# A change to a kernel

A Trainium2 kernel in Tile for eight cores. Each change is traced through the code before it is run; then its result is given, and at the end why.

## The inputs

From the reference program:

~~~python
D_MODEL = 1024
BATCH = 1
SEQ = 256
DEPTH = 2
N_HEADS = 8
HEAD_DIM = 64
QK_WIDTH = 2 * N_HEADS * HEAD_DIM
V_WIDTH = N_HEADS * 2 * HEAD_DIM
Q_BLOCK = 128
ATTN_SCALE = HEAD_DIM ** -0.5
CONV_WIDTH = 31
D_FF = 3584
N_EXPERTS = 8
TOP_K = 2
PLE_DIM = 256
N_EVEN = (DEPTH + 1) // 2
N_ODD = DEPTH // 2
NORM_EPS = 1e-6
LN_EPS = 1e-5
kernel_name = 'hybrid_diffattn_conformer_moe_ple'
~~~

The reference program's inputs, by name, type and shape, before any split over the cores:

~~~text
x: bfloat16 [1, 256, 1024]
p: bfloat16 [2, 1, 256, 256]
mix_norm_g: bfloat16 [2, 1024]
ffn_norm_g: bfloat16 [2, 1024]
attn_w_qkv: bfloat16 [1, 1024, 3072]
attn_w_o: bfloat16 [1, 1024, 1024]
attn_g_q: bfloat16 [1, 2, 64]
attn_g_k: bfloat16 [1, 2, 64]
attn_lam_q1: bfloat16 [1, 64]
attn_lam_k1: bfloat16 [1, 64]
attn_lam_q2: bfloat16 [1, 64]
attn_lam_k2: bfloat16 [1, 64]
attn_g_sub: bfloat16 [1, 128]
conv_w_pw1: bfloat16 [1, 1024, 2048]
conv_b_pw1: bfloat16 [1, 2048]
conv_w_dw: bfloat16 [1, 31, 1024]
conv_b_dw: bfloat16 [1, 1024]
conv_ln_g: bfloat16 [1, 1024]
conv_ln_b: bfloat16 [1, 1024]
conv_w_pw2: bfloat16 [1, 1024, 1024]
conv_b_pw2: bfloat16 [1, 1024]
ffn_w_gate: bfloat16 [1, 1024, 3584]
ffn_w_up: bfloat16 [1, 1024, 3584]
ffn_w_down: bfloat16 [1, 3584, 1024]
moe_w_router: bfloat16 [1, 1024, 8]
moe_b_router: bfloat16 [1, 8]
moe_w_gate: bfloat16 [1, 8, 1024, 3584]
moe_w_up: bfloat16 [1, 8, 1024, 3584]
moe_w_down: bfloat16 [1, 8, 3584, 1024]
ple_w_proj: bfloat16 [2, 256, 1024]
ple_norm_g: bfloat16 [2, 1024]
ple_gate_norm_g: bfloat16 [2, 1024]
ple_w_gate: bfloat16 [2, 1024, 1024]
~~~

## The kernel

This version passes the check below. Parts that the changes do not touch are left out, as marked.

~~~python
from concourse import mybir
import concourse.bass as bass
from concourse import dve_ops
C8 = ("core_a", "core_b", "hbm")
BF = mybir.dt.bfloat16
HF = mybir.dt.float16
I32 = mybir.dt.int32
U32 = mybir.dt.uint32
F32 = mybir.dt.float32
AF = mybir.ActivationFunctionType
OP = mybir.AluOpType
AX = mybir.AxisListType
GROUPS = [list(range(8))]
def input_shard_spec():
    return {
        "p": (None, None, C8, None),
        "conv_w_dw": (None, None, C8),
        "conv_b_dw": (None, C8),
# ... lines 19 to 26 left out
def kernel(tc, ins, outs):
    nc = tc.nc
    V, A, P, T, S = nc.vector, nc.scalar, nc.gpsimd, nc.tensor, nc.sync
    def dep(inst, on):
        tc.add_manual_dep(
            inst.ins, on.ins.name,
            mybir.DependencyInfo(mybir.DependencyClass.Sync, mybir.DependencyReason.DATA),
            reason="load after send",
# ... lines 35 to 41 stand in the diff
        YB = [ybp.tile([128, 512], F32, name=f"yb{i}") for i in range(4)]
        pid = S.partition_id()
# ... lines 44 to 65 stand in the diff
        S.dma_start(out=wo[:], in_=ins["attn_w_o"][0])
        x0 = sb.tile([128, 256], BF, name="x0")
        for j in range(4):
            S.dma_start(out=x0[32 * j:32 * j + 32, :], in_=ins["x"][0][bass.ds(pid * 32, 32), j * 256:(j + 1) * 256])
        g4_ = wk.tile([128, 2064], BF, name="g4", tag="ydst")
# ... lines 71 to 90 stand in the diff
            if gate_dep[0] is not None:
                dep(i, gate_dep[0])
        NB = 4
        W = []
        for i in range(NB):
            wg_ = sb.tile([128, 8 * 448 + 64], BF, name=f"wg{i}")
            wu_ = sb.tile([128, 8 * 448 + 64], BF, name=f"wu{i}")
            wd_ = sb.tile([128, 4, 1024], BF, name=f"wd{i}")
            P.memset(wg_[:, 3584:3648], 0.0)
            P.memset(wu_[:, 3584:3648], 0.0)
            P.memset(wd_[64:128, 3, :], 0.0)
            W.append((wg_, wu_, wd_))
        def load_ff(w, g, u, d, parts="gud"):
            wg, wu, wd = w
            if "g" in parts:
                load(wg[:, 0:3584].rearrange("p (k f) -> p k f", k=8), g.rearrange("(k p) f -> p k f", p=128))
            if "u" in parts:
                load(wu[:, 0:3584].rearrange("p (k f) -> p k f", k=8), u.rearrange("(k p) f -> p k f", p=128))
# ... lines 109 to 126 stand in the diff
                        pattern=[[-1, 128]], channel_multiplier=1)
        idh = sb.tile([128, 128], HF, name="idh")
        V.tensor_copy(out=idh[:], in_=ident[:])
        idf = sb.tile([128, 128], F32, name="idf")
        V.tensor_copy(out=idf[:], in_=ident[:])
        mask = sb.tile([128, 256], BF, name="mask")
        V.memset(mask[:], 0.0)
        P.affine_select(out=mask[:, 128:256], in_=mask[:, 128:256], compare_op=OP.is_ge, fill=-1e30, base=0,
                        pattern=[[-1, 128]], channel_multiplier=1)
        onesf = sb.tile([1, 128], F32, name="onesf")
        V.memset(onesf[:], 1.0)
        onesb = sb.tile([1, 128], BF, name="onesb")
# ... lines 139 to 144 stand in the diff
            t = sb.tile([n, 128], BF, name=nm)
            P.memset(t[:], 1.0)
            P.affine_select(out=t[:], in_=t[:], compare_op=OP.is_ge, fill=0.0, base=0, pattern=[[1, 128]],
                            channel_multiplier=-w)
            P.affine_select(out=t[:], in_=t[:], compare_op=OP.is_ge, fill=0.0, base=w - 1, pattern=[[-1, 128]],
                            channel_multiplier=w)
            return t
        iota = sb.tile([128, 513], HF, name="iota")
        P.iota(iota[:], pattern=[[1, 513]], base=0, channel_multiplier=0, allow_small_or_imprecise_dtypes=True)
        tri = sb.tile([128, 128], BF, name="tri")
        P.memset(tri[:], 1.0)
        P.affine_select(out=tri[:], in_=tri[:], compare_op=OP.is_gt, fill=0.0, base=0, pattern=[[1, 128]],
                        channel_multiplier=-1)
        ones = sb.tile([128, 128], BF, name="ones")
        P.memset(ones[:], 1.0)
# ... lines 160 to 162 left out
        V.tensor_reduce(out=e32[:], in_=idf[:].rearrange("p (j t) -> p t j", j=4), axis=AX.X, op=OP.add)
        m4 = sb.tile([128, 4, 32], F32, name="m4")
        V.tensor_scalar(out=m4[:], in0=e32[:].unsqueeze(1).to_broadcast([128, 4, 32]), scalar1=1.0 / 1024, scalar2=None, op0=OP.mult)
        e16 = sb.tile([128, 16], F32, name="e16")
        V.tensor_reduce(out=e16[:], in_=idf[:].rearrange("p (r t) -> p t r", r=8), axis=AX.X, op=OP.add)
        m8 = sb.tile([128, 8, 16], F32, name="m8")
        V.tensor_scalar(out=m8[:], in0=e16[:].unsqueeze(1).to_broadcast([128, 8, 16]), scalar1=1.0 / 1024, scalar2=None, op0=OP.mult)
        def sel(val, nm):
            t = sb.tile([128, 2, 32], BF, name=nm)
            V.memset(t[:], 0.0)
            for h in range(2):
                V.tensor_scalar(out=t[:, h, h * 16:(h + 1) * 16], in0=e16[:], scalar1=val, scalar2=None, op0=OP.mult)
            return t
        sel1 = sel(1.0, "sel1")
        selA = sel(16.0, "selA")
        def rsqrt(out, in_):
# ... lines 179 to 198 stand in the diff
            A.activation(out=junk[:], in_=x_all[:, b, :], func=AF.Square, accum_out=ss[:, b:b + 1])
        rs = wk.tile([128, 2], F32, name="rs")
# ... lines 201 to 218 stand in the diff
        A.activation(out=le[:], in_=ls[:], func=AF.Exp)
# ... lines 220 to 270 stand in the diff
            V.scalar_tensor_tensor(out=at[:, 0:n], in0=pe[:, 1, 0:n], scalar=rl[:, 1:2], in1=pe[:, 0, 0:n],
                                   op0=OP.mult, op1=OP.add)
            ap_ = ps([128, 2, 128], HF)
# ... lines 274 to 279 stand in the diff
        T.matmul(oTp[:, 128:256], lhsT=vv[:, 1, :], rhs=aT[:, 1, 128:256], start=False, stop=True)
        oT = sb.tile([128, 256], HF, name="oT")
        V.tensor_scalar(out=oT[:].rearrange("p (h s t) -> p s h t", h=2, s=8),
                        in0=oTp[:].rearrange("p (s h t) -> p s h t", s=8, h=2), scalar1=gs8[:, 0:1], scalar2=None, op0=OP.mult)
        osq = sb.tile([128, 256], BF, name="osq")
        A.activation(out=osq[:].rearrange("p (h s t) -> p s h t", h=2, s=8),
                     in_=oTp[:].rearrange("p (s h t) -> p s h t", s=8, h=2), func=AF.Square)
# ... lines 287 to 296 stand in the diff
                                                     rearrange="R (S t) h d -> S (R t) h d")
                gate_dep[0] = cc.last_trigger
                cc.wait_inc(cc.sems[0], inc, acquire=[dst[:]])
        def allgather(dst, src):
            with tc.collective(replica_groups=GROUPS, shared_outs=[dst[:]], sems=1) as cc:
                inc = cc.remote_dma_broadcast_einops(dst[:], src[:], remote_sem=cc.sems[0],
                                                     repeat="R (h t) d -> S (R t) h d", sizes={"h": 2})
                gate_dep[0] = cc.last_trigger
                cc.wait_inc(cc.sems[0], inc, acquire=[dst[:]])
        def reduce_q(ydst, s):
            xp = ps([128, 256])
            for j in range(4):
                for h in range(2):
                    T.matmul(xp[32 * j:32 * j + 32, :], lhsT=s[:, h, :], rhs=ydst[:, h, j * 256:(j + 1) * 256],
                             start=(h == 0), stop=(h == 1), tile_position=(0, 32 * j))
            return xp
        ysrc = wk.tile([128, 2, 1024], HF, name="ysrc", tag="ysrc")
        for h in range(2):
            for n in range(2):
                yp = ps([128, 512])
                T.matmul(yp[:], lhsT=oT[:, h * 128:(h + 1) * 128], rhs=wo[:, n * 512:(n + 1) * 512], start=True, stop=True)
                if n == 0:
# ... lines 319 to 334 stand in the diff
            T.matmul(gp_[:], lhsT=sel4[:], rhs=g4[:, 2 * i:2 * i + 2, :], start=True, stop=True)
            A.copy(out=gq[:, 2 * i:2 * i + 2, :], in_=gp_[:])
        lnp_ = ps([128, 2, 128])
# ... lines 338 to 343 stand in the diff
        def token_rstd(x):
            j_ = wk.tile([128, 256], BF, name="sqj")
            s1 = wk.tile([128, 1], F32, name="s1")
            A.activation(out=j_[:], in_=x[:], func=AF.Square, accum_out=s1[:])
            mp = ps([128, 1])
            T.matmul(mp[:], lhsT=m4[:].rearrange("p j t -> p (j t)"), rhs=s1[:], start=True, stop=True)
            r1 = wk.tile([128, 1], F32, name="r1")
            V.tensor_scalar(out=r1[:], in0=mp[:], scalar1=1e-6, scalar2=None, op0=OP.add)
            r2 = wk.tile([128, 1], F32, name="r2")
            rsqrt(r2[:], r1[:])
            return r2
        def ple_e(i):
            pp = ps([128, 2, 32], BF)
            for k in range(2):
                T.transpose(pp[:, k, :], p_own[:, i, k * 128:(k + 1) * 128], ident[0:32, 0:32])
            pT = wk.tile([128, 2, 32], BF, name="pT")
            V.tensor_copy(out=pT[:], in_=pp[:])
            ep = ps([128, 256])
            for j in range(4):
                for k in range(2):
                    T.matmul(ep[32 * j:32 * j + 32, :], lhsT=pT[:, k, :], rhs=wproj[:, i, k, j * 256:(j + 1) * 256],
                             start=(k == 0), stop=(k == 1), tile_position=(0, 32 * j))
            e_ = wk.tile([128, 256], F32, name="e_", tag="fa")
            V.tensor_scalar(out=e_[:], in0=ep[:], scalar1=1.0, scalar2=None, op0=OP.mult)
            r = token_rstd(e_)
            eh = sb.tile([128, 256], F32, name=f"eh{i}")
            V.scalar_tensor_tensor(out=eh[:], in0=e_[:], scalar=r[:, 0:1], in1=gq[:, PLE0 + i, :], op0=OP.mult, op1=OP.mult)
            V.tensor_scalar(out=eh[:], in0=eh[:], scalar1=0.5, scalar2=None, op0=OP.mult)
            return eh
        def normq(x, g, dt, r=None):
            r = r or token_rstd(x)
            h = wk.tile([128, 256], dt, name="hq" + str(dt)[-4:])
            V.scalar_tensor_tensor(out=h[:], in0=x[:], scalar=r[:, 0:1], in1=gq[:, g, :], op0=OP.mult, op1=OP.mult)
            return h
        def to_rows(h, dst, idn):
            for n in range(2):
                tp = ps([32, 512])
                for jj in range(2):
                    j = 2 * n + jj
                    T.matmul(tp[:, jj * 256:(jj + 1) * 256], lhsT=idn[:, 32 * j:32 * j + 32], rhs=h[:], start=True, stop=True)
                if n == 0:
                    V.tensor_copy(out=dst[:, 0:512], in_=tp[:])
                else:
                    A.copy(out=dst[:, 512:1024], in_=tp[:])
        def gather_T(src, dt, idn):
            hT = wk2.tile([128, 8, 256], dt, name="hT", tag="xs")
            for k2 in range(4):
                pt = ps([128, 2, 256], dt)
                for kk in range(2):
                    k = k2 * 2 + kk
                    for h in range(2):
                        T.transpose(pt[:, kk, h * 128:(h + 1) * 128], src[:, h, k * 128:(k + 1) * 128], idn[:])
                if k2 % 2 == 0:
                    V.tensor_copy(out=hT[:, k2 * 2:k2 * 2 + 2, :], in_=pt[:])
                else:
                    A.copy(out=hT[:, k2 * 2:k2 * 2 + 2, :], in_=pt[:])
            return hT
        h1s = wk.tile([32, 1024], HF, name="h1s", tag="hs")
        to_rows(normq(x1, FFN0, HF), h1s, idh)
# ... lines 403 to 409 stand in the diff
            wg, wu, wd = w
            act = wk2.tile([128, 4, 256], HF, name="act")
            for c, (f0, fn) in enumerate(FC):
                gp = ps([128, 256])
                up = ps([128, 256])
                for k in range(8):
                    T.matmul(gp[0:fn, :], lhsT=wg[:, k * 448 + f0:k * 448 + f0 + fn], rhs=hT[:, k, :], start=(k == 0), stop=(k == 7))
                for k in range(8):
                    T.matmul(up[0:fn, :], lhsT=wu[:, k * 448 + f0:k * 448 + f0 + fn], rhs=hT[:, k, :], start=(k == 0), stop=(k == 7))
                sl = wk2.tile([128, 256], F32, name="sl")
                A.activation(out=sl[0:fn, :], in_=gp[0:fn, :], func=AF.Silu)
                V.scalar_tensor_tensor(out=act[0:fn, c, :], in0=sl[0:fn, :], scalar=1.0 / 16, in1=up[0:fn, :],
                                       op0=OP.mult, op1=OP.mult)
            yp = YB
# ... lines 424 to 427 left out
                                 rhs=wd[0:fn, c, n * 512:(n + 1) * 512], start=(c == 0), stop=(c == 3))
            return yp
        def reduce_scatter(yp, dt, s):
            ysrc = wk.tile([128, 2, 1024], dt, name="ysrc", tag="ysrc")
            ydst = wk.tile([128, 2, 1024], dt, name="ydst", tag="ydst")
            for h in range(2):
                V.tensor_copy(out=ysrc[:, h, 0:512], in_=yp[h * 2][:])
# ... lines 435 to 442 stand in the diff
        xp = reduce_scatter(yp, HF, selA)
        load_e(1, "gu")
        x2 = wk.tile([128, 256], F32, name="x2", tag="xb")
        V.tensor_tensor(out=x2[:], in0=xp[:], in1=x1[:], op=OP.add)
        def q_matmul(xT, w):
            zp = ps([128, 256])
            for k in range(8):
# ... lines 450 to 453 left out
        def q_T(h, dt, idn):
            tp = ps([128, 2, 128], dt)
            for b in range(2):
                T.transpose(tp[:, b, :], h[:, b * 128:(b + 1) * 128], idn[:])
            xT = wk.tile([128, 4, 2, 32], dt, name="xT" + str(dt)[-4:])
            V.tensor_copy(out=xT[:].rearrange("p j b t -> p b j t"), in_=tp[:].rearrange("p b (j t) -> p b j t", j=4))
            return xT[:].rearrange("p j b t -> p (j b) t")
        def ple(i, x, w, eh, name, tag):
            zp = q_matmul(q_T(normq(x, GATE0 + i, HF), HF, idh), w)
            z = wk.tile([128, 256], F32, name="z", tag="fa")
            A.activation(out=z[:], in_=zp[:], func=AF.Tanh, scale=0.5)
            y = wk.tile([128, 256], F32, name=name, tag=tag)
            V.scalar_tensor_tensor(out=y[:], in0=z[:], scalar=1.0, in1=eh[:], op0=OP.add, op1=OP.mult)
            V.tensor_tensor(out=y[:], in0=y[:], in1=x[:], op=OP.add)
            return y
        x3 = ple(0, x2, gate0, eh0, "x3", "xa")
        h3s = wk.tile([32, 1024], HF, name="h3s", tag="hs")
        to_rows(normq(x3, MIX1, HF), h3s, idh)
        h3a = wk.tile([128, 2, 1024], HF, name="h3a", tag="ydst")
        allgather(h3a, h3s)
        load_e(1, "d")
        load_e(2, "gu")
        h3T = gather_T(h3a, HF, idh)
        dps = ps([128, 32], BF)
# ... lines 478 to 485 stand in the diff
        V.tensor_scalar(out=bgh[:], in0=vt[:, 11:12], scalar1=0.5, scalar2=None, op0=OP.mult)
        unat = sb.tile([128, 30 + 256], HF, name="unat")
        V.memset(unat[:, 0:30], 0.0)
        ap1 = ps([128, 256])
        gp1 = ps([128, 256])
        for j, pp in ((1, gp1), (0, ap1)):
            for k in range(8):
                T.matmul(pp[:], lhsT=pw1[:, k, j * 128:(j + 1) * 128], rhs=h3T[:, k, :], start=(k == 0), stop=(k == 7))
        tg = wk.tile([128, 256], F32, name="tg", tag="fa")
        A.activation(out=tg[:], in_=gp1[:], func=AF.Tanh, scale=0.5, bias=bgh[:, 0:1])
        a1 = wk.tile([128, 256], F32, name="a1", tag="fb")
        V.tensor_scalar(out=a1[:], in0=ap1[:], scalar1=vt[:, 10:11], scalar2=None, op0=OP.add)
        for h in range(2):
            V.scalar_tensor_tensor(
                out=unat[:, 30:286].rearrange("p (s h t) -> p s h t", s=8, h=2)[:, :, h, :],
                in0=tg[:, h * 128:(h + 1) * 128].rearrange("p (s t) -> p s t", s=8), scalar=1.0,
                in1=a1[:, h * 128:(h + 1) * 128].rearrange("p (s t) -> p s t", s=8), op0=OP.add, op1=OP.mult)
        cp = ps([128, 256])
        for k in range(31):
            T.matmul(cp[:], lhsT=diag[:, k, :], rhs=unat[:, k:k + 256], start=(k == 0), stop=(k == 30))
        cT = sb.tile([128, 2, 128], HF, name="cT")
        V.tensor_scalar(out=cT[:].rearrange("p h (s t) -> p s h t", s=8),
                        in0=cp[:].rearrange("p (s h t) -> p s h t", s=8, h=2),
                        scalar1=vt[:, 9:10], scalar2=None, op0=OP.add)
        c_src = sb.tile([128, 2, 128], HF, name="c_src")
        c_dst = sb.tile([128, 2, 128], HF, name="c_dst")
        csp = ps([128, 2, 128], HF)
        for h in range(2):
            T.transpose(csp[:, h, :], cT[:, h, :], idh[:])
# ... lines 515 to 521 stand in the diff
        for h in range(2):
            A.activation(out=cj[:], in_=c_dst[:, h, :], func=AF.Square, accum_out=st[:, 1, h:h + 1])
        lnp = ps([128, 2, 2])
        T.matmul(lnp[:], lhsT=m8[:].rearrange("p r t -> p (r t)"), rhs=st[:], start=True, stop=True)
        ln = sb.tile([128, 4, 2], F32, name="ln")
        V.tensor_copy(out=ln[:, 0, :], in_=lnp[:, 0, :])
        V.scalar_tensor_tensor(out=ln[:, 1, :], in0=ln[:, 0, :], scalar=-1.0, in1=ln[:, 0, :], op0=OP.mult, op1=OP.mult)
        V.scalar_tensor_tensor(out=ln[:, 1, :], in0=lnp[:, 1, :], scalar=1e-5, in1=ln[:, 1, :], op0=OP.add, op1=OP.add)
        rsqrt(ln[:, 2, :], ln[:, 1, :])
        un = wk.tile([128, 2, 128], F32, name="un", tag="fa")
        for h in range(2):
            V.tensor_scalar(out=un[:, h, :], in0=c_dst[:, h, :], scalar1=ln[:, 0, h:h + 1], scalar2=ln[:, 2, h:h + 1],
                            op0=OP.subtract, op1=OP.mult)
        V.tensor_tensor(out=un[:], in0=un[:], in1=lnq[:, 0:1, :].to_broadcast([128, 2, 128]), op=OP.mult)
        V.tensor_tensor(out=un[:], in0=un[:], in1=lnq[:, 1:2, :].to_broadcast([128, 2, 128]), op=OP.add)
        sw = wk.tile([128, 2, 128], HF, name="sw")
        A.activation(out=sw[:], in_=un[:], func=AF.Silu)
        swp = ps([128, 2, 128], HF)
        for h in range(2):
            T.transpose(swp[:, h, :], sw[:, h, :], idh[:])
        swT = wk.tile([128, 8, 2, 16], HF, name="swT")
        V.tensor_copy(out=swT[:].rearrange("p r h t -> p h r t"), in_=swp[:].rearrange("p h (r t) -> p h r t", r=8))
        x3b = wk.tile([128, 256], F32, name="x3b", tag="fb")
        V.tensor_tensor(out=x3b[:], in0=x3[:], in1=gq[:, BPW2, :], op=OP.add)
        x4p = q_matmul(swT[:].rearrange("p r h t -> p r (h t)"), pw2)
        x4 = wk.tile([128, 256], F32, name="x4", tag="xb")
        V.tensor_tensor(out=x4[:], in0=x4p[:], in1=x3b[:], op=OP.add)
        wrf = sb.tile([128, 8, 8], F32, name="wrf")
        A.copy(out=wrf[:], in_=wr[:])
        brp = ps([32, 8])
        T.matmul(brp[:], lhsT=onesb[:, 0:32], rhs=br[:], start=True, stop=True)
        brb = sb.tile([32, 8], F32, name="brb")
        V.tensor_copy(out=brb[:], in_=brp[:])
        h4f = normq(x4, FFN1, F32)
        h4b = wk.tile([128, 256], BF, name="h4b")
        A.copy(out=h4b[:], in_=h4f[:])
# ... lines 558 to 562 left out
        to_rows(h4b, h4s, ident)
        lg = sb.tile([32, 8], F32, name="lg")
        V.tensor_tensor(out=lg[:], in0=rp[:], in1=brb[:], op=OP.add)
        mx = sb.tile([32, 8], F32, name="mx")
        V.max(out=mx[:], in_=lg[:])
        w12 = sb.tile([32, 3], F32, name="w12")
        V.tensor_tensor(out=w12[:, 2:3], in0=mx[:, 0:1], in1=mx[:, 1:2], op=OP.subtract)
        A.activation(out=w12[:, 2:3], in_=w12[:, 2:3], func=AF.Tanh, scale=0.5)
        V.tensor_scalar(out=w12[:, 0:1], in0=w12[:, 2:3], scalar1=0.5, scalar2=0.5, op0=OP.mult, op1=OP.add)
        V.tensor_scalar(out=w12[:, 1:2], in0=w12[:, 2:3], scalar1=-0.5, scalar2=0.5, op0=OP.mult, op1=OP.add)
        ixu = sb.tile([32, 8], U32, name="ixu")
        V.max_index(out=ixu[:], in_max=mx[:], in_values=lg[:])
        ixf = sb.tile([32, 2], F32, name="ixf")
        V.tensor_copy(out=ixf[:], in_=ixu[:, 0:2])
        g1 = sb.tile([32, 8], F32, name="g1")
        V.tensor_scalar(out=g1[:], in0=iota[0:32, 0:8], scalar1=ixf[:, 0:1], scalar2=w12[:, 0:1], op0=OP.is_equal, op1=OP.mult)
        g2 = sb.tile([32, 8], F32, name="g2")
        V.tensor_scalar(out=g2[:], in0=iota[0:32, 0:8], scalar1=ixf[:, 1:2], scalar2=w12[:, 1:2], op0=OP.is_equal, op1=OP.mult)
        V.tensor_tensor(out=h4s[:, 1024:1032], in0=g1[:], in1=g2[:], op=OP.add)
# ... lines 582 to 587 stand in the diff
        cn8 = ps([8, 1])
        for h in range(2):
            T.matmul(cn8[:], lhsT=m[:, h, :], rhs=ones[:, 0:1], start=(h == 0), stop=(h == 1))
        cntp = ps([128, 8])
        for h in range(2):
            T.matmul(cntp[:], lhsT=ones[:], rhs=m[:, h, :], start=(h == 0), stop=(h == 1))
        posp = ps([128, 2, 8])
# ... lines 595 to 597 left out
        V.tensor_copy(out=cn8s[:], in_=cn8[:])
        cnb = sb.tile([8, 128], BF, name="cnb")
        V.tensor_scalar(out=cnb[:], in0=ones[0:8, :], scalar1=cn8s[:, 0:1], scalar2=None, op0=OP.mult)
# ... lines 601 to 603 left out
        V.tensor_scalar(out=ci[:, 0:8], in0=cntp[0:1, :], scalar1=1.0, scalar2=None, op0=OP.max)
        V.tensor_copy(out=ci[:, 8:16], in_=offp[0:1, :])
        posm = sb.tile([128, 2, 8], F32, name="posm")
        V.scalar_tensor_tensor(out=posm[:], in0=posp[:], scalar=1.0, in1=m[:], op0=OP.add, op1=OP.mult)
        WHY = "column sums of a 256-row 0/1 matrix with at most two ones in a row"
# ... lines 609 to 615 left out
        class Shapes:
            pass
# ... lines 618 to 625 left out
        def shape_regs(e):
            sh = []
            for eng, vals, full in ((T, cT_, False), (V, cV_, True), (A, cA_, True)):
                r = Shapes()
                shapes(eng, r, vals, full, e)
                sh.append(r)
            return sh
        SH = {}
        yT_ = wk.tile([128, 6144], BF, name="yT", tag="early")
        yT = yT_[:].rearrange("p (k s) -> p k s", k=8)
        G = sb.tile([128, 4, 256], BF, name="G")
        def moe_gather(e):
            SH[e] = shape_regs(e)
            rT, rV, rA = SH[e]
            pe_ = wk2.tile([128, 2, 256], BF, name="pe_")
            for h in range(2):
                V.tensor_scalar(out=pe_[:, h, :], in0=iota[:, 1:257], scalar1=posm[:, h, e:e + 1], scalar2=None, op0=OP.is_equal)
            xs = wk2.tile([128, 8, 256], BF, name="xs")
            for k2 in range(4):
                xp_ = ps([128, 2, 256])
                for kk in range(2):
                    k = 2 * k2 + kk
                    for h in range(2):
                        T.matmul(xp_[:, kk, :].shape_from_register(rT.s1), lhsT=h4a[:, h, k * 128:(k + 1) * 128],
                                 rhs=pe_[:, h, :].shape_from_register(rT.s1), start=(h == 0), stop=(h == 1))
                o_, i_ = xs[:, 2 * k2:2 * k2 + 2, :], xp_[:]
                if k2 % 2 == 0:
                    V.tensor_copy(out=o_.shape_from_register(rV.s2), in_=i_.shape_from_register(rV.s2))
                else:
                    A.activation(out=o_.shape_from_register(rA.s2), in_=i_.shape_from_register(rA.s2), func=AF.Copy)
            return xs
        def moe_act(e, xs):
            wg, wu, _ = ew[e]
            rT, rV, rA = SH[e]
            act = wk2.tile([128, 4, 256], BF, name="acte", tag="act")
            for c in range(4):
# ... lines 662 to 666 left out
                sl = wk2.tile([128, 256], F32, name="sl")
                A.activation(out=sl[:].shape_from_register(rA.s1), in_=gu[:, 0, :].shape_from_register(rA.s1), func=AF.Silu)
                V.custom_op(dve_ops.TENSOR_MUL_SAT, out=act[:, c, :].shape_from_register(rV.s1),
                            in0=sl[:].shape_from_register(rV.s1), in1=gu[:, 1, :].shape_from_register(rV.s1),
                            s0=3.3e38, s1=-3.3e38)
            return act
        def moe_down(e, act):
            wd = ew[e][2]
            rT, rV, rA = SH[e]
            for m2 in range(4):
                yp_ = YB[m2][:].rearrange("p (a b) -> p a b", a=2)
# ... lines 678 to 683 left out
                o_ = yT[:, 2 * m2:2 * m2 + 2, bass.ds(r.off, 256)]
# ... lines 685 to 687 left out
                else:
                    A.activation(out=o_, in_=i_, func=AF.Copy)
        def combine_weights():
            sl8 = sb.tile([128, 2, 8], F32, name="sl8")
            V.tensor_tensor(out=sl8[:], in0=offp[:].unsqueeze(1).to_broadcast([128, 2, 8]), in1=m[:], op=OP.mult)
            V.tensor_tensor(out=sl8[:], in0=sl8[:], in1=posm[:], op=OP.add)
            hl = sb.tile([128, 2, 4], F32, name="hl")
            V.tensor_reduce(out=hl[:, :, 0:1], in_=sl8[:], axis=AX.X, op=OP.max)
            V.tensor_reduce(out=hl[:, :, 1:2], in_=sl8[:], axis=AX.X, op=OP.add)
            V.tensor_tensor(out=hl[:, :, 1], in0=hl[:, :, 1], in1=hl[:, :, 0], op=OP.subtract)
            gw = sb.tile([128, 2, 8], F32, name="gw")
            V.tensor_tensor(out=gw[:], in0=sl8[:], in1=hl[:, :, 0:1].to_broadcast([128, 2, 8]), op=OP.is_equal)
            V.tensor_tensor(out=gw[:], in0=gw[:], in1=gates, op=OP.mult)
            V.tensor_reduce(out=hl[:, :, 2:3], in_=gw[:], axis=AX.X, op=OP.add)
            V.tensor_reduce(out=hl[:, :, 3:4], in_=gates, axis=AX.X, op=OP.add)
            V.tensor_tensor(out=hl[:, :, 3], in0=hl[:, :, 3], in1=hl[:, :, 2], op=OP.subtract)
            gt = wk.tile([128, 2, 2, 512], BF, name="gt", tag="ysrc")
            for h in range(2):
                for i in range(2):
                    V.tensor_scalar(out=gt[:, h, i, :], in0=iota[:, 1:513], scalar1=hl[:, h, i:i + 1],
                                    scalar2=hl[:, h, 2 + i:3 + i], op0=OP.is_equal, op1=OP.mult)
            for b2 in range(2):
                gp_ = ps([128, 2, 256])
                for bb in range(2):
                    b = 2 * b2 + bb
                    for h in range(2):
                        for i in range(2):
                            T.matmul(gp_[:, bb, h * 128:(h + 1) * 128], lhsT=gt[:, h, i, b * 128:(b + 1) * 128], rhs=ident[:],
                                     start=(i == 0), stop=(i == 1))
                V.tensor_copy(out=G[:, 2 * b2:2 * b2 + 2, :], in_=gp_[:])
# ... lines 718 to 733 stand in the diff
            for k in range(8):
                T.transpose(tp[:, k * 128:(k + 1) * 128], yT[:, k, b * 128:(b + 1) * 128], ident[:])
            yt = wk2.tile([128, 1024], BF, name="yt", tag="act")
            V.tensor_copy(out=yt[:, 0:512], in_=tp[:, 0:512])
            A.copy(out=yt[:, 512:1024], in_=tp[:, 512:1024])
            for h in range(2):
                for n in range(2):
                    T.matmul(yp[h * 2 + n][:], lhsT=G[:, b, h * 128:(h + 1) * 128], rhs=yt[:, n * 512:(n + 1) * 512],
# ... lines 742 to 744 left out
        V.tensor_tensor(out=x5[:], in0=xp[:], in1=x4[:], op=OP.add)
        x6 = ple(1, x5, gate1, eh1, "x6", "xb")
        x6b = wk.tile([128, 256], BF, name="x6b")
        V.tensor_copy(out=x6b[:], in_=x6[:])
        o6 = wk.tile([32, 1024], BF, name="o6", tag="hs")
        to_rows(x6b, o6, ident)
        o_all = wk.tile([128, 2, 1024], BF, name="o_all", tag="ydst")
        allgather(o_all, o6)
        ov = outs[0][0].rearrange("(r h t) d -> h r t d", r=8, h=2)
        for h in range(2):
            S.dma_start(out=ov[h], in_=o_all[:, h, :])
~~~

## The check

Each version is built for the chip and then run in the instruction-level simulator with its race detector on. The run must end, and the outputs must be finite and agree with the reference within bounds. A version can fail by a data race, a semaphore race, a deadlock, NaN or inf, wrong values, a read of memory that it has not written, or a refusal by the build. The simulator fills memory that was never written with NaN and refuses most reads of bytes that still belong to an earlier tile. Tile gives a tile its slot at its first write; tiles of one tag take their slots in the order in which the code first writes them, while other ready work may be reordered; a deadlock over slots is found when the kernel is built.

## Change 1, to the kernel above

~~~diff
--- before.py
+++ after.py
@@ -35,7 +35,6 @@
         )
     with tc.sbuf_pool(name="sb", bufs=1) as sb, tc.sbuf_pool(name="wk", bufs=1) as wk, \
             tc.sbuf_pool(name="wk2", bufs=2) as wk2, \
-            tc.sbuf_pool(name="sq", bufs=2) as sqp, \
             tc.psum_pool(name="ps", bufs=4) as psp, tc.psum_pool(name="yb", bufs=1) as ybp:
         def ps(shape, dt=F32):
             return psp.tile(shape, dt, name="ps", tag="ps")
@@ -44,22 +43,24 @@
         early = wk.tile([128, 6144], BF, name="early", tag="early")
         x_all = early[:, 0:2048].rearrange("p (b d) -> p b d", b=2)
         wqkv = early[:, 2048:5120].rearrange("p (k c) -> p k c", k=8)
-        S.dma_start(out=x_all, in_=ins["x"][0].rearrange("(b p) d -> p b d", p=128))
+        xs_ = ins["x"][0].rearrange("(b p) d -> p b d", p=128)
         wq_src = ins["attn_w_qkv"][0].rearrange("(k p) c -> p k c", p=128)
+        vec = sb.tile([16, 128], BF, name="vec")
+        row = sb.tile([1, 6, 128], BF, name="row")
+        A.preload_act_table_set("natural_log_exp_and_others")
+        S.dma_start(out=x_all[:, 0, :], in_=xs_[:, 0, :])
+        V.memset(vec[:], 0.0)
+        A.dma_start(out=vec[0:8, :], in_=ins["mix_norm_g"][0:1, :].rearrange("l (c p) -> (l c) p", p=128))
+        S.dma_start(out=x_all[:, 1, :], in_=xs_[:, 1, :])
         for j in range(3):
             S.dma_start(out=wqkv[:, :, j * 128:(j + 1) * 128],
                         in_=wq_src[:, :, bass.ds(pid * 128 + j * 1024, 128)])
-        vec = sb.tile([16, 128], BF, name="vec")
-        V.memset(vec[:], 0.0)
-        A.dma_start(out=vec[0:8, :], in_=ins["mix_norm_g"][0:1, :].rearrange("l (c p) -> (l c) p", p=128))
-        A.dma_start(out=vec[8:9, :], in_=ins["attn_g_sub"][:, :])
-        A.dma_start(out=vec[9:10, :], in_=ins["conv_b_dw"][:, :])
-        row = sb.tile([1, 2, 128], BF, name="row")
         A.dma_start(out=row[:, 0, :], in_=ins["attn_g_q"][:, :, :].rearrange("o c d -> o (c d)"))
         A.dma_start(out=row[:, 1, :], in_=ins["attn_g_k"][:, :, :].rearrange("o c d -> o (c d)"))
-        lam_in = sb.tile([1, 4, 64], BF, name="lam_in")
         for j, nm in enumerate(("attn_lam_q1", "attn_lam_k1", "attn_lam_q2", "attn_lam_k2")):
-            A.dma_start(out=lam_in[:, j, :], in_=ins[nm][:, :])
+            S.dma_start(out=row[:, 2 + j, 0:64], in_=ins[nm][:, :])
+        S.dma_start(out=vec[8:9, :], in_=ins["attn_g_sub"][:, :])
+        S.dma_start(out=vec[9:10, :], in_=ins["conv_b_dw"][:, :])
         S.dma_start(out=vec[10:12, :],
                     in_=ins["conv_b_pw1"][0].rearrange("(two c) -> two c", two=2)[:, bass.ds(pid * 128, 128)])
         wo = wk.tile([128, 1024], BF, name="wo", tag="hs")
@@ -71,20 +72,16 @@
         g4 = g4_[0:4, 0:2048].rearrange("j (v c) -> j v c", v=8)
         FFN0, FFN1, GATE0, GATE1, PLE0, PLE1, MIX1, BPW2 = range(8)
         for i, nm in ((0, "ffn_norm_g"), (2, "ple_gate_norm_g"), (4, "ple_norm_g")):
-            A.dma_start(out=g4[:, i:i + 2, :], in_=ins[nm][:, :].rearrange("l (j c) -> j l c", j=4))
-        A.dma_start(out=g4[:, 6, :], in_=ins["mix_norm_g"][1].rearrange("(j c) -> j c", j=4))
-        A.dma_start(out=g4[:, 7, :], in_=ins["conv_b_pw2"][0].rearrange("(j c) -> j c", j=4))
+            S.dma_start(out=g4[:, i:i + 2, :], in_=ins[nm][:, :].rearrange("l (j c) -> j l c", j=4))
+        S.dma_start(out=g4[:, 6, :], in_=ins["mix_norm_g"][1].rearrange("(j c) -> j c", j=4))
+        S.dma_start(out=g4[:, 7, :], in_=ins["conv_b_pw2"][0].rearrange("(j c) -> j c", j=4))
         ln8 = sb.tile([8, 2, 128], BF, name="ln8")
-        A.dma_start(out=ln8[:, 0, :], in_=ins["conv_ln_g"][0].rearrange("(r c) -> r c", r=8))
-        A.dma_start(out=ln8[:, 1, :], in_=ins["conv_ln_b"][0].rearrange("(r c) -> r c", r=8))
+        S.dma_start(out=ln8[:, 0, :], in_=ins["conv_ln_g"][0].rearrange("(r c) -> r c", r=8))
+        S.dma_start(out=ln8[:, 1, :], in_=ins["conv_ln_b"][0].rearrange("(r c) -> r c", r=8))
         p_own = sb.tile([32, 2, 256], BF, name="p_own")
-        A.dma_start(out=p_own[:], in_=ins["p"][:, 0].rearrange("l t d -> t l d"))
         dw_in = sb.tile([31, 128], BF, name="dw_in")
-        A.dma_start(out=dw_in[:], in_=ins["conv_w_dw"][0])
         wr = sb.tile([128, 8, 8], BF, name="wr")
-        A.dma_start(out=wr[:], in_=ins["moe_w_router"][0].rearrange("(k p) e -> p k e", p=128))
         br = sb.tile([1, 8], BF, name="br")
-        A.dma_start(out=br[:], in_=ins["moe_b_router"][:, :])
         gate_dep = [None]
         def load(out, in_):
             i = S.dma_start(out=out, in_=in_)
@@ -109,18 +106,25 @@
             if "d" in parts:
                 load(wd[:, 0:3, :], d[0:384, :].rearrange("(c p) n -> p c n", p=128))
                 load(wd[0:64, 3, :], d[384:448, :])
-        def load_sq(src, nm):
-            t = sqp.tile([128, 8, 1024], BF, name=nm, tag="sq")
+        SQ = [sb.tile([128, 8192], BF, name=f"sq{i}") for i in range(2)]
+        wd4 = sb.tile([128, 4, 1024], BF, name="wd4")
+        P.memset(wd4[64:128, 3, :], 0.0)
+        def load_sq(src, t):
+            v = t[:].rearrange("p (k c) -> p k c", k=8)
             sr = src.rearrange("(k p) c -> p k c", p=128)
             for h in range(2):
-                load(t[:, h * 4:h * 4 + 4, :], sr[:, h * 4:h * 4 + 4, :])
-            return t
-        ew = {e: W[(e + 1) % NB] for e in range(8)}
+                load(v[:, h * 4:h * 4 + 4, :], sr[:, h * 4:h * 4 + 4, :])
+            return v
+        ew = dict(zip(range(8), (W[1], W[2], W[3], W[0], (SQ[1][:, 0:3648], SQ[1][:, 3648:7296], wd4), W[1], W[2], W[3])))
         def load_e(e, parts="gud"):
             load_ff(ew[e], ins["moe_w_gate"][0, e], ins["moe_w_up"][0, e], ins["moe_w_down"][0, e], parts)
         ffw = W[0]
         load_ff(ffw, ins["ffn_w_gate"][0], ins["ffn_w_up"][0], ins["ffn_w_down"][0])
-        gate0 = load_sq(ins["ple_w_gate"][0], "gate0")
+        S.dma_start(out=p_own[:], in_=ins["p"][:, 0].rearrange("l t d -> t l d"))
+        S.dma_start(out=dw_in[:], in_=ins["conv_w_dw"][0])
+        S.dma_start(out=wr[:], in_=ins["moe_w_router"][0].rearrange("(k p) e -> p k e", p=128))
+        S.dma_start(out=br[:], in_=ins["moe_b_router"][:, :])
+        gate0 = load_sq(ins["ple_w_gate"][0], SQ[0])
         ident = sb.tile([128, 128], BF, name="ident")
         V.memset(ident[:], 0.0)
         P.affine_select(out=ident[:], in_=ident[:], compare_op=OP.not_equal, fill=1.0, base=0,
@@ -139,6 +143,8 @@
         V.memset(onesb[:], 1.0)
         inv128 = sb.tile([128, 1], BF, name="inv128")
         V.memset(inv128[:], 1.0 / 128)
+        eps6 = sb.tile([128, 1], F32, name="eps6")
+        V.memset(eps6[:], 1e-6)
         mhalf = sb.tile([128, 4], F32, name="mhalf")
         V.memset(mhalf[:], -0.5)
         def blocks(n, w, nm):
@@ -179,20 +185,18 @@
             n, m = in_.shape
             P.tensor_tensor(out=out, in0=in_, in1=mhalf[0:n, 0:m], op=OP.pow)
         vps = ps([128, 16], BF)
-        T.transpose(vps[:], vec[:], ident[0:16, 0:16])
+        T.transpose(vps[:, 0:8], vec[0:8, :], ident[0:8, 0:8])
         vt = sb.tile([128, 16], F32, name="vt")
-        V.tensor_copy(out=vt[:], in_=vps[:])
+        V.tensor_copy(out=vt[:, 0:8], in_=vps[:, 0:8])
         hT = wk2.tile([128, 8, 256], HF, name="hT", tag="xs")
-        for k2 in range(2):
-            pt = ps([128, 4, 256], BF)
-            for kk in range(4):
-                k = k2 * 4 + kk
-                for h in range(2):
-                    T.transpose(pt[:, kk, h * 128:(h + 1) * 128], x_all[:, h, k * 128:(k + 1) * 128], ident[:])
-                if kk % 2 == 0:
-                    V.tensor_scalar(out=hT[:, k, :], in0=pt[:, kk, :], scalar1=vt[:, k:k + 1], scalar2=None, op0=OP.mult)
-                else:
-                    A.activation(out=hT[:, k, :], in_=pt[:, kk, :], func=AF.Copy, scale=vt[:, k:k + 1])
+        for b in range(2):
+            pt = ps([128, 8, 128], BF)
+            for k in range(8):
+                T.transpose(pt[:, k, :], x_all[:, b, k * 128:(k + 1) * 128], ident[:])
+            V.tensor_tensor(out=hT[:, 0:4, b * 128:(b + 1) * 128], in0=pt[:, 0:4, :],
+                            in1=vt[:, 0:4].unsqueeze(2).to_broadcast([128, 4, 128]), op=OP.mult)
+            for k in range(4, 8):
+                A.activation(out=hT[:, k, b * 128:(b + 1) * 128], in_=pt[:, k, :], func=AF.Copy, scale=vt[:, k:k + 1])
         ss = wk.tile([128, 2], F32, name="ss")
         junk = wk.tile([128, 1024], BF, name="junk", tag="ysrc")
         for b in range(2):
@@ -201,18 +205,52 @@
         V.tensor_scalar(out=rs[:], in0=ss[:], scalar1=1.0 / 1024, scalar2=1e-6, op0=OP.mult, op1=OP.add)
         ems = wk.tile([128, 2], F32, name="ems")
         V.tensor_scalar(out=ems[:], in0=rs[:], scalar1=1e-6, scalar2=None, op0=OP.mult)
+        def lnexp(out, in_, **kw):
+            A.activation(out=out, in_=in_, func=AF.Ln, **kw)
+            A.activation(out=out, in_=out, func=AF.Exp, scale=-0.5)
         rs2 = wk.tile([128, 2], F32, name="rs2")
-        rsqrt(rs2[:], rs[:])
+        lnexp(rs2[:], rs[:])
         gq1 = wk.tile([1, 128], F32, name="gq1")
         V.scalar_tensor_tensor(out=gq1[:], in0=row[:, 0, :], scalar=0.125, in1=row[:, 1, :], op0=OP.mult, op1=OP.mult)
         gqp = ps([128, 128])
         T.matmul(gqp[:], lhsT=onesf[:], rhs=gq1[:], start=True, stop=True)
         gqk = sb.tile([128, 128], F32, name="gqk")
         V.tensor_copy(out=gqk[:], in_=gqp[:])
-        gs8 = sb.tile([128, 1], F32, name="gs8")
-        V.tensor_scalar(out=gs8[:], in0=vt[:, 8:9], scalar1=0.8, scalar2=None, op0=OP.mult)
+        qkT = sb.tile([128, 2, 256], HF, name="qkT")
+        vv = sb.tile([128, 2, 128], HF, name="vv")
+        qps = []
+        for b in range(2):
+            qp = ps([128, 384])
+            for k in range(8):
+                T.matmul(qp[:], lhsT=hT[:, k, b * 128:(b + 1) * 128], rhs=wqkv[:, k, :], start=(k == 0), stop=(k == 7))
+            qps.append(qp)
+        r4s, qns = [], []
+        for b in range(2):
+            sq = wk2.tile([128, 256], F32, name="sqqk", tag="sl")
+            A.activation(out=sq[:], in_=qps[b][:, 0:256], func=AF.Square)
+            s4 = wk2.tile([128, 4], F32, name="s4")
+            V.tensor_reduce(out=s4[:], in_=sq[:].rearrange("p (c d) -> p c d", c=4), axis=AX.X, op=OP.add)
+            r4 = wk2.tile([128, 4], F32, name="r4")
+            lnexp(r4[:], s4[:], scale=1.0 / 64, bias=ems[:, b:b + 1])
+            r4s.append(r4)
+        for b in range(2):
+            qp, r4 = qps[b], r4s[b]
+            qn = wk2.tile([128, 4, 64], HF, name="qn")
+            for c in range(2):
+                V.scalar_tensor_tensor(out=qn[:, c, :], in0=qp[:, c * 64:(c + 1) * 64], scalar=r4[:, c:c + 1],
+                                       in1=gqk[:, c * 64:(c + 1) * 64], op0=OP.mult, op1=OP.mult)
+            V.tensor_tensor(out=qn[:, 2:4, :], in0=qp[:, 128:256].rearrange("p (c d) -> p c d", c=2),
+                            in1=r4[:, 2:4].unsqueeze(2).to_broadcast([128, 2, 64]), op=OP.mult)
+            A.activation(out=vv[:, b, :], in_=qp[:, 256:384], func=AF.Copy, scale=rs2[:, b:b + 1])
+            tp = ps([128, 2, 128], HF)
+            for j in range(2):
+                T.transpose(tp[:, j, :], qn[:, 2 * j:2 * j + 2, :].rearrange("p c d -> p (c d)"), idh[:])
+            if b == 0:
+                V.tensor_copy(out=qkT[:, :, b * 128:(b + 1) * 128], in_=tp[:])
+            else:
+                A.copy(out=qkT[:, :, b * 128:(b + 1) * 128], in_=tp[:])
         lp = wk.tile([1, 2, 64], F32, name="lp")
-        V.tensor_tensor(out=lp[:], in0=lam_in[:, 0::2, :], in1=lam_in[:, 1::2, :], op=OP.mult)
+        V.tensor_tensor(out=lp[:], in0=row[:, 2:6:2, 0:64], in1=row[:, 3:6:2, 0:64], op=OP.mult)
         ls = wk.tile([1, 2], F32, name="ls")
         V.tensor_reduce(out=ls[:], in_=lp[:], axis=AX.X, op=OP.add)
         le = wk.tile([1, 2], F32, name="le")
@@ -220,51 +258,36 @@
         nl = wk.tile([1, 1], F32, name="nl")
         V.tensor_tensor(out=nl[:], in0=le[:, 1:2], in1=le[:, 0:1], op=OP.subtract)
         V.tensor_scalar(out=nl[:], in0=nl[:], scalar1=-0.2, scalar2=None, op0=OP.add)
-        lam_ps = ps([128, 1])
-        T.matmul(lam_ps[:], lhsT=onesf[:], rhs=nl[:], start=True, stop=True)
-        nlam = sb.tile([128, 1], F32, name="nlam")
-        V.tensor_copy(out=nlam[:], in_=lam_ps[:])
-        qkT = sb.tile([128, 2, 256], HF, name="qkT")
-        vv = sb.tile([128, 2, 128], HF, name="vv")
-        for b in range(2):
-            qp = ps([128, 384])
-            for k in range(8):
-                T.matmul(qp[:], lhsT=hT[:, k, b * 128:(b + 1) * 128], rhs=wqkv[:, k, :], start=(k == 0), stop=(k == 7))
-            sq = wk.tile([128, 256], F32, name="sqqk", tag="fa")
-            A.activation(out=sq[:], in_=qp[:, 0:256], func=AF.Square)
-            A.activation(out=vv[:, b, :], in_=qp[:, 256:384], func=AF.Copy, scale=rs2[:, b:b + 1])
-            s4 = wk.tile([128, 4], F32, name="s4")
-            V.tensor_reduce(out=s4[:], in_=sq[:].rearrange("p (c d) -> p c d", c=4), axis=AX.X, op=OP.add)
-            V.tensor_scalar(out=s4[:], in0=s4[:], scalar1=1.0 / 64, scalar2=ems[:, b:b + 1], op0=OP.mult, op1=OP.add)
-            r4 = wk.tile([128, 4], F32, name="r4")
-            rsqrt(r4[:], s4[:])
-            qn = wk2.tile([128, 4, 64], HF, name="qn")
-            for c in range(2):
-                V.scalar_tensor_tensor(out=qn[:, c, :], in0=qp[:, c * 64:(c + 1) * 64], scalar=r4[:, c:c + 1],
-                                       in1=gqk[:, c * 64:(c + 1) * 64], op0=OP.mult, op1=OP.mult)
-            V.tensor_tensor(out=qn[:, 2:4, :], in0=qp[:, 128:256].rearrange("p (c d) -> p c d", c=2),
-                            in1=r4[:, 2:4].unsqueeze(2).to_broadcast([128, 2, 64]), op=OP.mult)
-            tp = ps([128, 2, 128], HF)
-            for j in range(2):
-                T.transpose(tp[:, j, :], qn[:, 2 * j:2 * j + 2, :].rearrange("p c d -> p (c d)"), idh[:])
-            A.copy(out=qkT[:, :, b * 128:(b + 1) * 128], in_=tp[:])
         aT = sb.tile([128, 2, 256], HF, name="aT")
+        sps, rls, pes = [], [], []
         for b in range(2):
             n = 128 * (b + 1)
-            sp = [ps([128, 256]), ps([128, 256])]
+            sp = [YB[2 * b + c][:, 0:256] for c in range(2)]
             for c in range(2):
                 T.matmul(sp[c][:, 0:n], lhsT=qkT[c * 64:(c + 1) * 64, 0, b * 128:(b + 1) * 128],
                          rhs=qkT[c * 64:(c + 1) * 64, 1, 0:n], start=True, stop=False)
                 T.matmul(sp[c][:, 0:n], lhsT=ident[:], rhs=mask[:, 256 - n:256], start=False, stop=True)
+            sps.append(sp)
+        nlam = sb.tile([128, 1], F32, name="nlam")
+        lam_ps = ps([128, 1])
+        T.matmul(lam_ps[:], lhsT=onesf[:], rhs=nl[:], start=True, stop=True)
+        V.tensor_copy(out=nlam[:], in_=lam_ps[:])
+        for b in range(2):
+            n = 128 * (b + 1)
             nm = wk2.tile([128, 2], F32, name="nm")
             l2 = wk2.tile([128, 2], F32, name="l2")
             pe = wk2.tile([128, 2, 256], F32, name="pe", tag="act")
             for c in range(2):
-                V.tensor_reduce(out=nm[:, c:c + 1], in_=sp[c][:, 0:n], axis=AX.X, op=OP.max, negate=True)
-                A.activation(out=pe[:, c, 0:n], in_=sp[c][:, 0:n], func=AF.Exp, bias=nm[:, c:c + 1],
+                V.tensor_reduce(out=nm[:, c:c + 1], in_=sps[b][c][:, 0:n], axis=AX.X, op=OP.max, negate=True)
+                A.activation(out=pe[:, c, 0:n], in_=sps[b][c][:, 0:n], func=AF.Exp, bias=nm[:, c:c + 1],
                              accum_out=l2[:, c:c + 1])
+            rls.append(l2)
+            pes.append(pe)
+        for b in range(2):
+            n = 128 * (b + 1)
+            pe = pes[b]
             rl = wk2.tile([128, 2], F32, name="rl")
-            V.reciprocal(out=rl[:], in_=l2[:])
+            V.reciprocal(out=rl[:], in_=rls[b][:])
             V.tensor_tensor(out=rl[:, 1:2], in0=rl[:, 1:2], in1=nlam[:], op=OP.mult)
             V.tensor_scalar(out=pe[:, 0, 0:n], in0=pe[:, 0, 0:n], scalar1=rl[:, 0:1], scalar2=None, op0=OP.mult)
             at = wk2.tile([128, 256], HF, name="at")
@@ -274,6 +297,11 @@
             for kb in range(b + 1):
                 T.transpose(ap_[:, kb, :], at[:, kb * 128:(kb + 1) * 128], idh[:])
             A.copy(out=aT[:, 0:b + 1, b * 128:(b + 1) * 128], in_=ap_[:, 0:b + 1, :])
+        vp2 = ps([128, 16], BF)
+        T.transpose(vp2[:], vec[:], ident[0:16, 0:16])
+        V.tensor_copy(out=vt[:, 8:16], in_=vp2[:, 8:16])
+        gs8 = sb.tile([128, 1], F32, name="gs8")
+        V.tensor_scalar(out=gs8[:], in0=vt[:, 8:9], scalar1=0.8, scalar2=None, op0=OP.mult)
         oTp = ps([128, 256])
         T.matmul(oTp[:, 0:128], lhsT=vv[:, 0, :], rhs=aT[:, 0, 0:128], start=True, stop=True)
         T.matmul(oTp[:, 128:256], lhsT=vv[:, 0, :], rhs=aT[:, 0, 128:256], start=True, stop=False)
@@ -287,10 +315,8 @@
         osp = ps([128, 2])
         for h in range(2):
             T.matmul(osp[:, h:h + 1], lhsT=osq[:, h * 128:(h + 1) * 128], rhs=inv128[:], start=True, stop=True)
-        os_ = wk.tile([128, 2], F32, name="os")
-        V.tensor_scalar(out=os_[:], in0=osp[:], scalar1=1e-6, scalar2=None, op0=OP.add)
         ro = wk.tile([128, 2], F32, name="ro")
-        rsqrt(ro[:], os_[:])
+        lnexp(ro[:], osp[:], bias=eps6[:, 0:1])
         def alltoall(dst, src):
             with tc.collective(replica_groups=GROUPS, shared_outs=[dst[:]], sems=1) as cc:
                 inc = cc.remote_dma_broadcast_einops(dst[:], src[:], remote_sem=cc.sems[0],
@@ -319,16 +345,7 @@
                     V.tensor_scalar(out=ysrc[:, h, 0:512], in0=yp[:], scalar1=ro[:, h:h + 1], scalar2=None, op0=OP.mult)
                 else:
                     A.activation(out=ysrc[:, h, 512:1024], in_=yp[:], func=AF.Copy, scale=ro[:, h:h + 1])
-        ydst = wk.tile([128, 2, 1024], HF, name="ydst", tag="ydst")
-        alltoall(ydst, ysrc)
-        wproj_ = wk.tile([128, 6144], BF, name="wproj", tag="early")
-        wproj = wproj_[:, 0:4096].rearrange("p (i k c) -> p i k c", i=2, k=2)
-        for i in range(2):
-            load(wproj[:, i], ins["ple_w_proj"][i].rearrange("(k p) c -> p k c", p=128))
-        pw1 = sb.tile([128, 8, 256], BF, name="pw1")
-        pw1_src = ins["conv_w_pw1"][0].rearrange("(k p) c -> p k c", p=128)
-        for j in range(2):
-            load(pw1[:, :, j * 128:(j + 1) * 128], pw1_src[:, :, bass.ds(pid * 128 + j * 1024, 128)])
+        A.preload_act_table_set("silu_and_others")
         gq = sb.tile([128, 8, 256], BF, name="gq")
         for i in range(4):
             gp_ = ps([128, 2, 256])
@@ -338,6 +355,12 @@
         T.matmul(lnp_[:], lhsT=sel8[:], rhs=ln8[:], start=True, stop=True)
         lnq = sb.tile([128, 2, 128], BF, name="lnq")
         A.copy(out=lnq[:], in_=lnp_[:])
+        ydst = wk.tile([128, 2, 1024], HF, name="ydst", tag="ydst")
+        alltoall(ydst, ysrc)
+        wproj_ = wk.tile([128, 6144], BF, name="wproj", tag="early")
+        wproj = wproj_[:, 0:4096].rearrange("p (i k c) -> p i k c", i=2, k=2)
+        for i in range(2):
+            load(wproj[:, i], ins["ple_w_proj"][i].rearrange("(k p) c -> p k c", p=128))
         xp = reduce_q(ydst, sel1)
         x1 = wk.tile([128, 256], F32, name="x1", tag="xa")
         V.tensor_tensor(out=x1[:], in0=xp[:], in1=x0[:], op=OP.add)
@@ -403,7 +426,15 @@
         h1a = wk.tile([128, 2, 1024], HF, name="h1a", tag="ydst")
         allgather(h1a, h1s)
         h1T = gather_T(h1a, HF, idh)
-        pw2 = load_sq(ins["conv_w_pw2"][0], "pw2")
+        eh0 = ple_e(0)
+        eh1 = ple_e(1)
+        diag_ = wk.tile([128, 6144], BF, name="diag", tag="early")
+        diag = diag_[:, 0:31 * 128].rearrange("p (k c) -> p k c", k=31)
+        pw1 = diag_[:, 4096:6144].rearrange("p (k c) -> p k c", k=8)
+        pw1_src = ins["conv_w_pw1"][0].rearrange("(k p) c -> p k c", p=128)
+        for j in range(2):
+            load(pw1[:, :, j * 128:(j + 1) * 128], pw1_src[:, :, bass.ds(pid * 128 + j * 1024, 128)])
+        pw2 = load_sq(ins["conv_w_pw2"][0], SQ[1])
         load_e(0)
         FC = ((0, 128), (128, 128), (256, 128), (384, 64))
         def ffn(w, hT):
@@ -435,8 +466,6 @@
                 A.copy(out=ysrc[:, h, 512:1024], in_=yp[h * 2 + 1][:])
             alltoall(ydst, ysrc)
             return reduce_q(ydst, s)
-        eh0 = ple_e(0)
-        eh1 = ple_e(1)
         eh0 = ple_e(0)
         eh1 = ple_e(1)
         yp = ffn(ffw, h1T)
@@ -478,8 +507,8 @@
         T.transpose(dps[:, 0:31], dw_in[:], ident[0:31, 0:31])
         dwT = sb.tile([128, 31], F32, name="dwT")
         V.tensor_scalar(out=dwT[:], in0=dps[:, 0:31], scalar1=0.5, scalar2=None, op0=OP.mult)
-        diag_ = wk.tile([128, 6144], BF, name="diag", tag="early")
-        diag = diag_[:, 0:31 * 128].rearrange("p (k c) -> p k c", k=31)
+        eh0 = ple_e(0)
+        eh1 = ple_e(1)
         for k in range(31):
             P.tensor_scalar(out=diag[:, k, :], in0=ident[:], scalar1=dwT[:, k:k + 1], scalar2=None, op0=OP.mult)
         bgh = sb.tile([128, 1], F32, name="bgh")
@@ -515,7 +544,7 @@
         V.tensor_copy(out=c_src[:], in_=csp[:])
         alltoall(c_dst, c_src)
         load_e(2, "d")
-        gate1 = load_sq(ins["ple_w_gate"][1], "gate1")
+        gate1 = load_sq(ins["ple_w_gate"][1], SQ[0])
         st = wk.tile([128, 2, 2], F32, name="st")
         V.tensor_reduce(out=st[:, 0, :], in_=c_dst[:], axis=AX.X, op=OP.add)
         cj = wk.tile([128, 128], BF, name="cj")
@@ -582,6 +611,7 @@
         h4a = wk.tile([128, 2, 1032], BF, name="h4a", tag="ydst")
         allgather(h4a, h4s)
         load_e(3)
+        load_e(4)
         gates = h4a[:, :, 1024:1032]
         m = sb.tile([128, 2, 8], BF, name="m")
         V.tensor_scalar(out=m[:], in0=gates, scalar1=0.0, scalar2=None, op0=OP.is_gt)
@@ -718,16 +748,14 @@
         xs = moe_gather(0)
         acts = None
         for e in range(8):
-            if e >= NB - 1 and e + 0 < 8:
-                pass
             act = moe_act(e, xs)
             if e == 0:
                 combine_weights()
             if e < 7:
                 xs = moe_gather(e + 1)
             moe_down(e, act)
-            if 0 <= e + NB < 8:
-                load_e(e + NB)
+            if e < 3:
+                load_e(e + 5)
         yp = YB
         for b in range(4):
             tp = ps([128, 1024], BF)
~~~

### Trace

1. Hunks, in order.
   - Pool `sq` goes.
   - The first loads are reordered. `row` grows to [1,6,128] and absorbs `lam_in`. Vector loads move from the A queue to the S queue.
   - `p_own`, `dw_in`, `wr`, `br` load after `ffw`.
   - `SQ[0..1]` and `wd4` are new `sb` tiles. `load_sq` fills a given tile. `ew` is remapped.
   - `eps6` is new.
   - `vec` is transposed twice, and the x transposes are regrouped by row block.
   - `lnexp` replaces three `rsqrt` calls. The QKV stage is split into loops, and scores go to the `YB` banks.
   - The gain broadcast moves before the first `alltoall`.
   - `pw1` moves into tag `early` beside `diag`. `ple_e` is called at three places.
   - `gate1` goes to `SQ[0]`, and `load_e(4)` comes early. The expert loop loads e+5 for e<3.

2. `row`: the four lambda vectors land in rows 2, 3, 4, 5. `row[:, 2:6:2, 0:64]` picks 2 and 4 (q1, q2); `row[:, 3:6:2, 0:64]` picks 3 and 5 (k1, k2). The pairing matches the old `0::2` and `1::2`. Columns 64:128 of those rows are unwritten and unread.

3. `vec`: does the early transpose read rows not yet loaded? `vec[0:8, :]` is loaded after the memset, with a 0:8 identity. It fills `vps[:, 0:8]`, and only those columns are copied. `vp2` later transposes 16 rows, with rows 12 to 15 zero from the memset, and fills `vt[:, 8:16]`. The first read of column 8 is `gs8`, after that copy, and columns 9 to 11 are read later still. Every byte has a writer.

4. x transposes: `pt` is 8·128·2 = 2048 bytes, one bank. The Trainium skill's PSUM page says a 2-byte transpose overwrites and never accumulates, so eight into one bank are safe. For b=0, VectorE writes hT k 0..3 and ScalarE k 4..7, columns 0:128; b=1 takes 128:256. `tensor_tensor` has one PSUM input; the other is `vt` broadcast from SBUF. Same-bank reads by two engines are serialized by Tile.

5. `lnexp`: exp(-0.5·ln y) is y^-0.5. For `r4`, y = s4/64 + ems, the old expression. For `ro`, y = osp + 1e-6 through `eps6`, written by a memset. All arguments are positive. Bias and output are SBUF operands, and `osp` is a legal PSUM input.

6. Slots in the split loops. Two `qp` banks are held of four, `tp` takes another, and the `ps` order stays feasible. `r4`, `s4`, `qn`, `l2` and `pe` each have two instances in `wk2` with bufs=2, so lists over b=0,1 fit. Scores use `YB[2*b+c]`: banks 0,1 for b=0 and 2,3 for b=1. In each, a start=True matmul is followed by the mask matmul over the same 128 or 256 columns. The FFN overwrites the banks later, ordered through the tiles.

7. `ew`: e0..e3 use W1, W2, W3, W0; e4 uses `SQ[1]` with `wd4`; e5..e7 use W1..W3. Trip e=0 loads 5 into W1 after expert 0's reads, e=2 loads 7 into W3, and e=3 loads nothing. `load_e(4)` overwrites `pw2`, whose last reader `x4p` is traced earlier. W0 takes e3 after the FFN. `gate1` into `SQ[0]` follows `ple(0, ...)`. All of these are tracked WAR edges.

8. Expert 4 has no zeroed padding: columns 3584:3648 and 7232:7296 of `SQ[1]` keep old `pw2` weights. Is a 128-wide last chunk harmed? At k=7 it would read 3520:3648, all written by `pw2` (8192 columns), so nothing is NaN. Rows 64..127 of act chunk 3 then hold finite values, clamped by `TENSOR_MUL_SAT`, and meet `wd4[64:128, 3, :]`, memset to zero. The product is 0. The exact matmul lines are left out.

9. Space, per partition. Growth: wd4 +8192, pw1 −4096, row/lam_in +512, small tiles about +64, so about 4.6 KiB; the SQ pair equals the old pool's 32768.
   - W 91136; SQ and wd4 40960; `early` 12288; `ydst` 4128; `ysrc` 4096; `hs` 2080; gq 4096: 158784.
   - wk2: xs 8192, act 4096, sl 2048, pe_ 2048, qn 1024, at 1024, small 320: 18752, so 177536.
   - Inputs and constants (x0, ln8, p_own, dw_in, row, vec, identities, mask, iota, selectors, m4, m8): about 10.1 KB, so about 187650.
   - Attention, conv, G, eh, lnq, gqk tiles: about 11.1 KB, so about 198750.
   - wk xa, xb, fa, fb and the norm and transpose temporaries: about 9.9 KB. Small tiles: about 2.9 KB.
   
   The total is about 211.5 KB against about 212,800 bytes. It fits narrowly, and some tiles are in left-out lines.

10. The `early` tag, one slot: early, wproj, diag, yT. The first write of `diag_` is now `load(pw1...)`, traced after the first `ple_e` pair. Two more pairs reading `wproj` follow: one before `ffn`, one after `dwT`. Do they read overwritten bytes? `wproj` is released only after all of its accessors, so the pw1 load waits for the third pair.

11. Is that a cycle? The third pair would have to need something behind the pw1 load. It needs `p_own`, `ident`, `wproj`, `m4`, `gq`. Its `e_` needs tag `fa` free from `z` of `ple(0, ...)`, which needs `x2`, the FFN and `gate0`. Its `eh0` slot needs the second `eh0`, read by `ple(0, ...)`. Its `ps` banks follow `h3T` and `dps`, which need `h3a` and `dw_in`. None of these reads `diag_` or `pw1`.

12. Could the waiting load hold the queue? Later S loads (pw2, experts 0 and 1, gate and up of expert 2) are other ready work and may be placed ahead; `dep` only orders a load after a collective, never a collective after a load. `diag[:, k, :]` writes and the pw1 reads by `gp1` come after the third pair. The loads merely become late. Whether the scheduler keeps a blocked load from holding a collective rests on that reordering, so this is the weakest point.

13. Overlap inside `diag_`: diag uses 0:3968, pw1 4096:6144, disjoint. `yT` waits for both. Repeated `ple_e` calls give identical values; `ple(0)` uses the second `eh0`, `ple(1)` the third `eh1`.

14. `alltoall` is now traced after the `g4` reads that share tag `ydst`, a simpler order than before. `A.preload_act_table_set` changes only the active table; the Trainium skill's ScalarE page says a load is put before each activation that needs one.

15. Weighing: no fault is certain. The first risk is the pw1 load waiting for a slot across later `wproj` reads (D), then the space margin (H). The riskiest new access is the third `ple_e` read of `wproj`; it is closed by release after all accessors and by `e_`, `eh` and `ps` having no path from `load(pw1...)`. The forecast is a pass.

Verdict before the run: it passes the check (chance of passing: 64 in 100).

### Result

The version passed the check.

## Why change 1 passed

A near version read memory that it had not written, or went out of bounds:

~~~text
concourse.bass_interp.WorkerFailure: Worker process crashed during simulation: 1 (exit code 1), 2 (exit code 1), 3 (exit code 1), 4 (exit code 1), 5 (exit code 1), 6 (exit code 1), 7 (exit code 1), 8 (exit code 1)
Worker 1 raised RuntimeError: Attempt to read data for sbuf tensor wd4_181 (id: 31) accessed memory that's uninitialized
(The other workers' errors are in this exception's `raised`, and on stderr.)
~~~

From that version to this one:

~~~diff
--- before.py
+++ after.py
@@ -612,4 +612,5 @@
         allgather(h4a, h4s)
         load_e(3)
+        load_e(4)
         gates = h4a[:, :, 1024:1032]
         m = sb.tile([128, 2, 8], BF, name="m")
~~~

The easiest break is expert 4. The new `ew` gives it `(SQ[1][:, 0:3648], SQ[1][:, 3648:7296], wd4)`, outside the W rotation. The loop no longer loads e+4: `if e < 3: load_e(e + 5)` fetches only 5, 6 and 7. Experts 0 to 3 have calls of their own, so expert 4's only load is `load_e(4)` after `load_e(3)`.

That call writes all three operands. In `wd4` it fills chunks 0 to 2 and rows 0:64 of chunk 3; `P.memset(wd4[64:128, 3, :], 0.0)` fills the rest. It is traced after `x4p`, the last reader of `pw2` in `SQ[1]`, and before the loop, so Tile orders it between them.

The near version lacks just this line. Its message, "sbuf tensor wd4_181 ... accessed memory that's uninitialized", fits: only the memset had written `wd4`, and `moe_down(4, ...)` reads it. `SQ[1]` is not named, because all 8192 columns held `pw2`; gate and up would have been stale but initialized. The rule, from the check's terms and the message, is that every byte of a weight tile that a matmul reads needs an earlier write. The old kernel was covered by `load_e(e + NB)`, which at e=0 loaded expert 4.

On a chip. No chip run of this version is shown, and a pass in the simulator leaves that open.

The trace in hindsight. Step 7 comes nearest to deciding the case: it lists the loop's loads as 5 and 7 for e=0 and e=2, nothing at e=3, and orders `load_e(4)` after `x4p`. It never says that this call is the sole writer of most of `wd4`; step 8 credits only the memset, and step 15 ranks the `wproj` reads first. The pass settles two doubts for this build: space fits (step 9) and the late pw1 load makes no cycle (steps 10 to 12). Step 8 rested partly on left-out matmul lines, step 9 on rounded sums and left-out tiles, and step 12 on a guess about reordering.

To carry over. When a change gives one item of a rotation its own buffers and shifts the loop's prefetch index, list for every item the call or calls that load all of it before its first read; a zeroed pad or a reused buffer does not replace those loads.
